# A change to a kernel

A Trainium2 kernel in raw Bass. Each change is traced through the code before it is run; then its result is given, and at the end why.

## The inputs

From the reference program:

~~~python
D_MODEL = 1024
BATCH = 1
SEQ = 256
DEPTH = 2
GRID_W = 64
CTX_LEN = 256
HEAD_DIM = 64
AXIS_DIM = HEAD_DIM // 2
ROPE_THETA = 10000.0
EPS = 1e-6
Q_BLOCK = 128
N_MOD = 6
GLA_HEADS = 4
GLA_DK = 64
GLA_DV = 128
GLA_GATE_RANK = 16
GLA_GATE_NORM = 16.0
GLA_CHUNK = 64
ATT_HEADS = 8
ATT_KV_HEADS = 2
SWA_HEADS = 16
SWA_KV_HEADS = 2
SWA_WINDOW = 128
MOE_GROUPS = 4
MOE_EXPERTS_PER_GROUP = 4
MOE_TOPK = 2
D_EXPERT = 256
EVEN_WIDTHS = (GLA_HEADS * GLA_DK, GLA_HEADS * GLA_DK, GLA_HEADS * GLA_DV, GLA_HEADS * GLA_DV,
               2 * GLA_GATE_RANK, ATT_HEADS * HEAD_DIM, ATT_KV_HEADS * HEAD_DIM, ATT_KV_HEADS * HEAD_DIM)
EVEN_IN = sum(EVEN_WIDTHS)
EVEN_MIX = GLA_HEADS * GLA_DV + ATT_HEADS * HEAD_DIM
ODD_Q = SWA_HEADS * HEAD_DIM
ODD_KV = SWA_KV_HEADS * HEAD_DIM
ODD_IN = ODD_Q + 2 * ODD_KV
ODD_MIX = ODD_Q
N_EVEN = (DEPTH + 1) // 2
N_ODD = DEPTH // 2
DEPTH_2 = 4
N_MIXERS = 4
RMS_EPS = 1e-6
NEG_INF = -1e30
TINY = 1e-30
A_HEADS = D_MODEL // HEAD_DIM
def setup_inputs(seed=0):
    out = dict(first_inputs(seed))
    for name, value in second_inputs(seed + 1).items():
        if name != "x":
            out[name + "_2"] = value
    return out
def setup_inputs(seed=0):
    import zlib
    import numpy as np
    out = dict(_drawn_inputs(seed))
    spreads = {}
    factors = {'norm_mix': 2.797,
     'gla_gate_b': 2.914,
     'gla_out_norm': 5.802,
     'att_q_norm': 8.0,
     'att_k_norm': 8.0,
     'swa_sink': 8.0,
     'swa_q_norm': 8.0,
     'swa_k_norm': 8.0,
     'router_group_b': 55.698,
     'router_expert_b': 18.489,
     'a_cmp_pos_k_2': 14.43,
     'b_sub_gain_2': 29.808,
     'norm_ffn': 3.551,
     'norm_post_2': 4.157}
    for name, (base, spread) in spreads.items():
        noise = np.random.default_rng([zlib.crc32(name.encode()), seed]).standard_normal(out[name].shape)
        drawn = base * np.exp(spread * noise) if base else spread * noise
        out[name] = jnp.asarray(drawn.astype(out[name].dtype))
    for name, factor in factors.items():
        out[name] = (out[name] * factor).astype(out[name].dtype)
    return out
~~~

## The kernel

This version passes the check below. Parts that the changes do not touch are left out, as marked.

~~~python
from contextlib import ExitStack
import numpy as np
import concourse.bass as bass
from concourse import mybir
F32 = mybir.dt.float32
F32R = mybir.dt.float32r
U32 = mybir.dt.uint32
ACT = mybir.ActivationFunctionType
ALU = mybir.AluOpType
AX = mybir.AxisListType
P = 128
S = 256
D = 1024
KT = D // P
LAT, CTX = 0, 1
NT = 2 * S // P
# ... lines 17 to 23 left out
HD = 64
QSCALE = HD ** -0.5
N_MOD = 6
# ... lines 27 to 37 stand in the diff
LAMBDA_INIT = 0.8 - 0.6 * float(np.exp(-0.3))
IN_BLOCKS = {2: 7, 3: 8, 4: 7, 5: 8}
# ... lines 40 to 54 left out
TILE_ORDER = tile_order(TILES)
# ... lines 56 to 59 left out
UNIT_ORDER = tile_order(UNITS)
# ... lines 61 to 67 left out
    at, out = 0, {}
# ... lines 69 to 72 left out
SMALL, N_SMALL = fields([
    ("cond", KT * 2), ("mod_b", 2 * 48), ("norm_mix", 2 * KT), ("norm_ffn", 2 * KT), ("norm_pre", 4 * KT),
    ("gate_b", 4), ("att_q", HD), ("att_k", HD), ("swa_q", HD), ("swa_k", HD), ("gla_norm", GLA_DV),
    ("sub_gain", 2 * HD), ("router_b", 2 * 20), ("sink", 16), ("lam", 4 * HD), ("pos_k", 16), ("pos_v", 16),
# ... lines 77 to 86 stand in the diff
    [("mod_early", 2 * MOD_EARLY), ("in0", 9 + 2 * MOD_BETWEEN), ("mod_late", 2 * (MOD_STEPS - MOD_EARLY - MOD_BETWEEN)), ("out0", 4),
     ("experts0", len(RING_CHUNKS)),
# ... lines 89 to 93 left out
def const_arrays():
    p = np.arange(P)
    t = np.arange(S).reshape(LT, P)
    k = np.arange(S)
    dist = t[:, :, None] - k[None, None, :]
    causal = np.where(dist >= 0, -dist, NEG)
    inv = (np.float32(10000.0) ** (-np.arange(0, 32, 2, dtype=np.float32) / np.float32(32))).astype(np.float32)
# ... lines 101 to 111 stand in the diff
    cd = t[:, :, None] - end[None, None, :]
    sl = np.array(alibi(16))
# ... lines 114 to 118 left out
    const = np.concatenate([np.eye(P), pack(causal), pack(rope), pick, pack(masks)], 1)
    before = (p[:, None] < p[None, :]).astype(np.float32)
# ... lines 121 to 151 left out
def host_layout(a):
# ... lines 153 to 186 left out
    for at in range(0, P, 32):
# ... lines 188 to 206 left out
    const, late, dilated = const_arrays()
# ... lines 208 to 212 left out
class Banks:
    def __init__(self, banks, full, free):
        self.banks, self.full, self.free = banks, full, free
        self.fills = self.drains = 0
    def take(self, pe):
        n = self.fills
        if n >= len(self.banks):
            pe.wait_ge(self.free, n - len(self.banks) + 1)
        self.fills += 1
        return self.banks[n % len(self.banks)]
    def drained(self, pe, fills=None):
        fills = self.fills if fills is None else fills
        if fills:
            pe.wait_ge(self.free, fills)
    def filled_bank(self, eng):
        self.drains += 1
        eng.wait_ge(self.full, self.drains)
        return self.banks[(self.drains - 1) % len(self.banks)]
class Seen:
    def __init__(self, eng):
        self.eng, self.count = eng, {}
    def next(self, semaphore, n=1):
        self.count[semaphore.name] = self.count.get(semaphore.name, 0) + n
        self.eng.wait_ge(semaphore, self.count[semaphore.name])
# ... lines 237 to 239 left out
def build_program(nc, d_x, d_ctx, d_w, d_small, d_post, d_const, d_late, d_dilated, d_out, layers=6):
    with ExitStack() as stack:
        def sb(name, *shape):
            return stack.enter_context(nc.sbuf_tensor(name, [P, *shape], F32))
        def sem(name):
            return stack.enter_context(nc.semaphore(name))
        def shared(dtype):
            return [nc.sbuf_tensor(f"{name}_{dtype.name}", [P, *shape], dtype)
                    for name, shape in (("x", (NT, D)), ("ring", (SLOTS, HALF)), ("hT", (KT * 2 * S,)),
                                        ("Z", (NT * 2336,)), ("mix", (NT, D)), ("arena", (8200,)))]
        bank = [stack.enter_context(nc.psum_tensor(f"bank{i}", [P, 512], F32)) for i in range(8)]
        with ExitStack() as zone:
            x, ring, hT_flat, Z, mix, arena = (zone.enter_context(t) for t in shared(F32))
# ... lines 253 to 259 stand in the diff
        scratch = sb("scratch", 1024)
        stat = sb("stat", 768)
# ... lines 262 to 283 left out
        def cn(name):
            lo, hi = CONST[name]
            return const[:, lo:hi]
# ... lines 287 to 293 stand in the diff
        band = late("band").rearrange("p (t k) -> p t k", t=LT)
        cmp_bias = late("cmp_bias").rearrange("p (t n) -> p t n", t=LT)
# ... lines 296 to 308 left out
        a_full, a_free = sem("a_full"), sem("a_free")
        s_full, s_free = sem("s_full"), sem("s_free")
        v_full, v_free = sem("v_full"), sem("v_free")
        masks_loaded = sem("masks_loaded")
# ... lines 313 to 319 left out
        sums_ready = sem("sums_ready")
# ... lines 321 to 326 left out
        x_ready = sem("x_ready")
        heads_ready = sem("heads_ready")
# ... lines 329 to 334 stand in the diff
        max_ready = sem("max_ready")
        probs_ready = sem("probs_ready")
# ... lines 337 to 340 left out
        pairs_full, pairs_free = sem("pairs_full"), sem("pairs_free")
# ... lines 342 to 358 left out
        dve_step = sem("dve_step")
# ... lines 360 to 375 left out
        A = Banks(bank[0:4], a_full, a_free)
        SC = Banks(bank[4:6], s_full, s_free)
        V = Banks(bank[6:8], v_full, v_free)
# ... lines 379 to 384 left out
        stick_sum = [arena[:, 5632 + 768 * b:6400 + 768 * b] for b in range(2)]
        stick_p = [hT_spare[:, 768 * b:768 * (b + 1)] for b in range(2)]
# ... lines 387 to 392 stand in the diff
        moe_at = {}
        zs = {0: Z[:, :].rearrange("p (t n) -> p t n", t=NT),
# ... lines 395 to 406 left out
        mod_rows_late = mix[:, 0:NT, 768:896]
        qT = ar(0, 1024).rearrange("p (f t) -> p f t", f=2)
# ... lines 409 to 414 stand in the diff
        kst = rows[:, 0:1024].rearrange("p (d f j k) -> p d f j k", d=2, f=2, j=2)
        state = rows[:, 1024:2048].rearrange("p (d f v) -> p d f v", d=2, f=2)
# ... lines 417 to 442 left out
        blk = [ar(4096 + 960 * b, 960).rearrange("p (l n) -> p l n", l=16) for b in range(2)]
# ... lines 444 to 462 left out
        head_ss = stat[:, 320:400]
# ... lines 464 to 504 left out
        def _(act):
            seen = Seen(act)
            def drain(*copies, func=ACT.Copy):
                b = A.filled_bank(act)
                for dst, src, scale, bias in copies:
                    f = func if bias is None else ACT.Identity
                    i = nc.scalar.activation(dst, src(b), f, scale=scale, bias=0.0 if bias is None else bias)
                i.then_inc(a_free, 1)
            mod_copies = [0]
            def mod_copy(rows, n=1):
                for _ in range(min(n, MOD_STEPS - mod_copies[0])):
                    mod_copies[0] += 1
                    act.wait_ge(mod_full, mod_copies[0])
                    nc.scalar.activation(rows, mod_bank[:, :].rearrange("p (j n) -> p j n", j=4), ACT.Copy).then_inc(mod_copied, 1)
            tables = [None]
            def log_exp():
                if tables[0] != "log_exp":
                    nc.scalar.preload_act_table_set("natural_log_exp_and_others")
                    tables[0] = "log_exp"
# ... lines 524 to 749 left out
            def first_layer(i):
# ... lines 751 to 786 left out
                def after(n, t):
                    whole["y", i, n, t] = A.drains
# ... lines 789 to 800 left out
                if i == 0:
# ... lines 802 to 806 left out
                    whole["gates2", 0] = A.drains
# ... lines 808 to 814 left out
                whole["gates2", i] = A.drains
                route_exps(i)
                chunk_high(STREAM["experts1"][0] + 1)
                grouped_experts()
            def gla():
# ... lines 820 to 846 stand in the diff
            def attention_heads(i):
                if i == 0:
                    q_features(aq, 4, NT, QSCALE)
                    for v in range(2):
                        drain((ak[:, v * 512:(v + 1) * 512], lambda b: b[:, :], 1.0, None))
                    for s in range(2):
                        keys = 512 if s == 0 else 256
                        n_u = LT * 8
                        for u in range(n_u + 2):
# ... lines 856 to 858 left out
                            if u < n_u:
                                seen.next(max_ready)
                                exp_probs(u, bank[2 + u % 4][:, 0:keys], p_ring[u % 3][:, 0:keys], s * 16 + u).then_inc(probs_ready, 1)
# ... lines 862 to 865 left out
                else:
                    for v in range(2):
                        drain((ak[:, v * 512:(v + 1) * 512], lambda b: b[:, :], 1.0, None))
                    q_features(aq, 8, LT, QSCALE)
                    n_u = LT * 16
                    for u in range(n_u + 2):
# ... lines 872 to 874 left out
                        if u < n_u:
                            seen.next(max_ready)
                            exp_probs(u, bank[2 + u % 4][:, :], p_ring[u % 3][:, 0:512], u, scale=head_rstd[:, root_of(u):root_of(u) + 1])
                            nc.scalar.activation(esink[:, u:u + 1], sm("sink")[:, u % 16:u % 16 + 1], ACT.Exp,
                                                 bias=nmax[:, u:u + 1]).then_inc(probs_ready, 1)
# ... lines 880 to 932 left out
            def sparse():
# ... lines 934 to 942 left out
                nc.scalar.activation(gates.rearrange("p (t n) -> p t n", t=LT), zs[2][:, :, 3584:3632], ACT.Exp,
                                     scale=-1.0).then_inc(cmp_out, 1)
# ... lines 945 to 1000 left out
                def head_sums(g):
                    act.wait_ge(head_values, g + 1)
                    for n in range(4):
                        at = slice(g % 2 * 512 + n * 2 * HD, g % 2 * 512 + (n + 1) * 2 * HD)
                        m = nc.scalar.activation(weighed[:, n * 2 * HD:(n + 1) * 2 * HD], mix[:, g // 2, at], ACT.Square,
                                                 accum_out=head_ss[:, 4 * g + n:4 * g + n + 1])
                    m.then_inc(sums_ready, 1)
# ... lines 1008 to 1059 left out
        def _(pe):
# ... lines 1061 to 1113 left out
            def mod_late(n):
                for _ in range(min(n, MOD_STEPS - mod_steps[0])):
                    mod_step(mod_rows_late)
# ... lines 1117 to 1216 left out
            def gate_row_products(i, T, which):
                for s in range(T // LT):
                    for h in range(2):
# ... lines 1220 to 1224 left out
                        m.then_inc(a_full, 1)
            def head_features(src, n_ft, T):
                per = 4 // T
                for j in range(n_ft // per):
                    b = A.take(pe)
                    for n in range(per):
                        for t in range(T):
                            i = nc.tensor.transpose(b[:, (n * T + t) * P:(n * T + t + 1) * P], src(t, j * per + n), ident)
                    i.then_inc(a_full, 1)
            def attend(n_u, score, turn, weigh, lag_events, lead=2, between=None, paired=False, turned=A, filler=DENSE, last=None,
# ... lines 1235 to 1238 left out
                for step in range(n_u + lead + 1):
# ... lines 1240 to 1256 left out
                    if step > lead:
                        turned.drained(pe, pT_at[step - lead - 1])
                        weigh(step - lead - 1)
            def turn_blocks(src, n, b):
                for j in range(n):
                    i = nc.tensor.transpose(b[:, j * P:(j + 1) * P], src[:, j * P:(j + 1) * P], ident)
# ... lines 1263 to 1280 stand in the diff
                        for f in range(2):
                            for odd in range(2):
                                r = slice(64 * odd, 64 * odd + 64)
                                o = (n * 2 + f) * P
                                i = nc.tensor.matmul(banks[odd][:, o:o + P], left(f)[r, keys], right(f)[r, queries],
                                                     start=True, stop=True)
                                if n == 1 and f == 1:
                                    i.then_inc(pairs_full, 1)
                for s in range(2):
                    at = [slice(s * S + j * P, s * S + (j + 1) * P) for j in range(2)]
# ... lines 1291 to 1339 stand in the diff
                                i = nc.tensor.matmul(b[:, h * P:(h + 1) * P], a[:, s, js, h, :],
                                                     z[:, 2 * s + js, 512 + h * P:512 + (h + 1) * P],
                                                     start=(s == CTX and h == 0 and js == 0), stop=(js == 1), skip_group_check=True)
# ... lines 1343 to 1345 left out
            def first_attention(i):
                if i == 0:
# ... lines 1348 to 1351 left out
                    A.drained(pe)
                    q4 = aq.rearrange("p (f t) -> p f t", f=4)
                    k4 = ak[:, 0:1024].rearrange("p (v t) -> p v t", v=2)
                    for s in range(2):
                        keys = 512 if s == 0 else 256
# ... lines 1357 to 1410 left out
            def ranks(i, T, n):
# ... lines 1412 to 1415 left out
                for d in range(1, T):
                    nc.tensor.matmul(b[:, n * d:n * T], dense[:, 0:P], picks[:, 0:n * (T - d)], start=False, stop=(d == T - 1),
                                     skip_group_check=True)
# ... lines 1419 to 1825 left out
            def stick():
# ... lines 1827 to 1838 left out
                def suffix(s):
                    seen.next(stick_soft)
                    for n in range(2):
                        b, soft = ST.banks[(2 * s + n) % 6], stick_sum[s % 2][:, 384 * n:384 * (n + 1)]
                        nc.tensor.matmul(b[:, 0:384], later_sum, soft, start=False, stop=False, skip_group_check=True)
                        nc.tensor.matmul(b[:, P:2 * P], whole_sum, soft[:, 2 * P:3 * P], start=False, stop=True,
                                         skip_group_check=True).then_inc(stick_summed, 1)
# ... lines 1846 to 1881 left out
        def _(dve):
            seen = Seen(dve)
            own = {}
            ve = nc.vector
            def signal(ins, semaphore):
                ins.then_inc(semaphore, 1)
                own[semaphore.name] = own.get(semaphore.name, 0) + 1
                return own[semaphore.name]
            def then(ins, semaphore=dve_step):
                dve.wait_ge(semaphore, signal(ins, semaphore))
# ... lines 1892 to 1933 left out
            def rows_low(t, name="project"):
                high, low = split_views(name, LT)
                for h in range(2):
                    at = (slice(None), slice(4 * h, 4 * h + 4), slice(t * P, (t + 1) * P))
                    dve.wait_ge(a_free, split_drains[features_split[0]])
# ... lines 1939 to 1941 left out
            def modulation(lo, hi, scaled):
# ... lines 1943 to 1945 left out
                for i, which in scaled:
                    col = 48 * i + (8, 32)[which]
# ... lines 1948 to 1950 left out
            def head_squares(src, H, d, at, last=False):
                then(ve.tensor_tensor(scratch2[:, 0:H * d], src, src, ALU.mult))
                then(ve.tensor_reduce(head_ss[:, at:at + H], scratch2[:, 0:H * d].rearrange("p (h d) -> p h d", h=H), AX.X, ALU.add),
                     sums_ready if last else dve_step)
# ... lines 1955 to 1960 left out
            def rotate(src, H, t, turned):
# ... lines 1962 to 1968 left out
                ve.tensor_tensor(x1, tmp[0], tmp[1], ALU.subtract)
                then(ve.tensor_tensor(x2, tmp[2], tmp[3], ALU.add))
# ... lines 1971 to 1978 stand in the diff
                    inv_root()
                scale_heads(z[:, t, 1536:2176], 10, HD, 10 * t)
                gain_heads(z[:, t, 1536:2048], 8, sm("att_q"))
                gain_heads(z[:, t, 2048:2176], 2, sm("att_k"))
                if t < LT:
                    rotate(z[:, t, 1536:2176], 10, t, mix[:, :, 0:512])
                n = twice(mix[:, t, 512:768], z[:, t, 2048:2176], 2)
                if t == NT - 1:
                    signal(n, heads_ready)
            def heads_second(first):
# ... lines 1989 to 1995 left out
                dve.wait_ge(a_free, whole["k", 1])
# ... lines 1997 to 2009 left out
                for half in range(2):
                    at = slice(512 * half, 512 * (half + 1))
                    for t in range(LT):
                        dve.wait_ge(a_free, whole["q", 1, half, t])
# ... lines 2014 to 2021 left out
                        dve.wait_ge(heads_ready if t == LT - 1 else dve_step, signal(m, heads_ready if t == LT - 1 else dve_step))
                    for t in range(LT):
# ... lines 2024 to 2029 stand in the diff
                        at = slice((2 * d + f) * 512, (2 * d + f + 1) * 512)
# ... lines 2031 to 2042 stand in the diff
                            n = ve.tensor_tensor_scan(cum[:, d, f, s, 1:S + 1], X[0][:, lo:lo + S], X[1][:, lo:lo + S], 0.0,
                                                      ALU.add, ALU.subtract)
                then(n)
                def halves(v, m):
                    w = v.rearrange("p g (b two m) -> p g b two m", two=2, m=m)
# ... lines 2048 to 2091 stand in the diff
                        signal(n, pairs_free)
                dve.wait_ge(pairs_free, own["pairs_free"])
                decayed(0)
# ... lines 2095 to 2125 stand in the diff
                    then(ve.tensor_copy(mix[:, t, 0:512], b[:, :]), v_free)
                    head_squares(mix[:, t, 0:512], 4, GLA_DV, 4 * t, t == NT - 1)
# ... lines 2128 to 2134 left out
            def attention_first():
                for s in range(2):
                    keys = 512 if s == 0 else 256
# ... lines 2138 to 2197 left out
            def routing(i, T):
                L = route[:, 0:20 * T].rearrange("p (t n) -> p t n", t=T)
                gl, el = L[:, :, 0:4], L[:, :, 4:20]
# ... lines 2201 to 2211 left out
                bias = sm("router_b")[:, 20 * i:20 * i + 20]
# ... lines 2213 to 2748 left out
        def _(pool):
# ... lines 2750 to 2805 left out
            if layers > 1:
                pool.wait_ge(gla_done, 1)
                pool.dma_start(phase[:, 0:N_LATE], d_late).then_inc(late_loaded, 16)
                pool.wait_ge(late_loaded, 16)
                nc.gpsimd.tensor_copy(earlier[:, :], late("before")).then_inc(earlier_ready, 1)
# ... lines 2811 to 2822 left out
            for i in range(2, layers):
# ... lines 2824 to 2837 left out
                if i == 2 and layers > 4:
                    pool.dma_start(rows[:, 0:N_DILATED], d_dilated).then_inc(dilated_loaded, 16)
        @block.sync
        def _(sp):
            n_early = SMALL["lam"][0]
# ... lines 2843 to 2855 stand in the diff
                                 post_row[:, :].unsqueeze(1).broadcast_to([P, TILES, D])).then_inc(sent_cleared, 16)
                slot = tenancy[n][0]
                if n >= SLOTS:
                    sp.wait_ge(*tenancy[n - SLOTS][1:])
                at = n if n < STREAM["experts0"][1] else n + AFTER_TILES if n < STREAM["experts1"][1] else n + AFTER_UNITS
                sp.dma_start(ring[:, slot, :], d_w[at]).then_inc(slot_full[slot], 16)
            def tile_loads():
                first = STREAM["experts0"][0]
                spare = {}
                def load_part(c):
                    part, j = TILE_ORDER[c]
                    if c >= M_SLOTS:
                        sp.wait_ge(tile_used, c - M_SLOTS + 1)
                    elif c < SLOTS:
                        sp.wait_ge(*tenancy[first + c - SLOTS][1:])
# ... lines 2871 to 2876 left out
                    sp.dma_start(tile_raw(c), src).then_inc(tile_full(c)[0], 16)
                def load_x(j):
                    if j < TILES:
                        if j >= 2:
                            sp.wait_ge(xt_full, 2 * (j - 1))
                        sp.dma_start(sent_x[j % 2], sent[j * P:(j + 1) * P, :]).then_inc(sent_loaded[j % 2], 16)
                for c in range(SLOTS):
                    load_part(c)
                sp.wait_ge(rows_sent, 16 * 2 * NT)
                sp.wait_ge(places_ready, 2)
# ... lines 2887 to 2897 left out
            def unit_loads():
# ... lines 2899 to 2901 left out
                def load_part(c):
                    part, u = UNIT_ORDER[c]
# ... lines 2904 to 2957 left out
~~~

## The check

Each version is built for the chip and then run in the instruction-level simulator with its race detector on. The run must end, and the outputs must be finite and agree with the reference within bounds. A version can fail by a data race, a semaphore race, a deadlock, NaN or inf, wrong values, a read of memory that it has not written, or a refusal by the build. The simulator fills memory that was never written with NaN and refuses most reads of bytes that still belong to an earlier tile. The race detector takes semaphore waits and drains, with what follows from them, as order. Queue order serves between TensorE's matmuls and transposes, except in the row-tile case below; on another engine it does not order a compute instruction's write after an earlier compute instruction's read, whatever the distance. It also counts as data races, when nothing orders them, two engines on one PSUM bank and 32-partition quadrant, reads included; two matmuls from different row tiles of one tiling mode into one bank and quadrant; and two Pool instructions in which different Q7 cores both read or both write the same 16 partitions, the cores being counted from each operand's start partition. A wait on an engine's compute instruction covers its earlier compute instructions. Most reads of SBUF or PSUM bytes last written under another tensor's name are refused, padding included.

## Change 1, to the kernel above

~~~diff
--- before.py
+++ after.py
@@ -27,11 +27,15 @@
 MOD_STEPS = 2 * N_MOD * D // 512
 MOD_EARLY = 2 * D // 512
 MOD_BETWEEN = 4
-MOD_GATES, MOD_START, MOD_LEVEL = 1, 2, 2
+MOD_GATES, MOD_START = 1, 2
+MOD_LEVELS = [1, 2, 2, 2, 2, 2, 2, 0]
 GLA_H, GLA_DK, GLA_DV = 4, 64, 128
 GLA_GATE_NORM = 16.0
 GATE_RANK = 16
-LEVELS = [128, 64, 32, 16, 8, 4, 2, 1]
+LEVELS = [64, 32, 16, 8, 4, 2, 1, 128]
+MASKED = [m for m in LEVELS if m < 64]
+PLAIN = [n for n, m in enumerate(LEVELS) if m >= 64]
+N_MASKS = len(MASKED) * P
 NE, NG, EPG = 16, 4, 4
 FE = 256
 CMP_N, CMP_L, CMP_ST = (S - 32) // 16 + 1, 32, 16
@@ -77,10 +81,10 @@
     ("router_w", 2 * KT * 20), ("lr_w", KT * 32), ("gl_w", KT * 48), ("gate_w", 2 * 256),
     ("w2_k", 2 * 128), ("w2_v", 2 * 64)])
 CONST, N_CONST = fields([("ident", P), ("causal", LT * S), ("rope", LT * 64), ("pick", 2),
-                         ("gla_masks", 2 * 7 * P)])
+                         ("gla_masks", N_MASKS)])
 LATE, N_LATE = fields([("band", LT * 512), ("cmp_bias", LT * 16 * CMP_N), ("cmp_valid", LT * CMP_N),
                        ("before", P), ("one", 1), ("iota", P), ("e128", NE), ("e15", NE), ("spare", 8), ("fold32", 20), ("fold64", 48)])
-PHASE = max(2 * 7 * P, N_LATE)
+PHASE = max(N_MASKS, N_LATE)
 DILATED, N_DILATED = fields([("dilated", 3 * LT * S), ("earlier_keys", P), ("later_sum", P), ("whole_sum", P),
                               ("dilated_q", 6)])
 STREAM, N_LOADS = fields(
@@ -101,11 +105,10 @@
     row, col = (np.arange(S) // 64).astype(np.float32), (np.arange(S) % 64).astype(np.float32)
     ang = np.stack([row[:, None] * inv, col[:, None] * inv], 1)
     rope = np.stack([np.cos(ang), np.sin(ang)], 1).reshape(LT, P, 64)
-    masks = np.zeros((2, 7, P, P))
-    for n, m in enumerate(LEVELS[1:]):
+    masks = np.zeros((len(MASKED), P, P))
+    for n, m in enumerate(MASKED):
         blk, right = p // (2 * m), (p // m) % 2
-        fwd = (blk[:, None] == blk[None, :]) & (right[:, None] == 0) & (right[None, :] == 1)
-        masks[0, n], masks[1, n] = fwd, fwd.T
+        masks[n] = (blk[:, None] == blk[None, :]) & (right[:, None] != right[None, :])
     band = np.zeros((LT, P, 512))
     band[:, :, :S] = np.where(np.abs(dist) <= 128, 0.0, NEG)
     end = CMP_ST * np.arange(CMP_N) + CMP_L - 1
@@ -253,7 +256,7 @@
         x_r, ring_low, hT_r, Z_r, mix_r, arena_r = (stack.enter_context(t) for t in shared(F32R))
         ring_high = stack.enter_context(nc.sbuf_tensor("ring_high", [P, SLOTS, HALF], F32R))
         rows = sb("rows", 2 * D)
-        const = sb("const", N_CONST - 2 * 7 * P)
+        const = sb("const", N_CONST - N_MASKS)
         phase = sb("phase", PHASE)
         small = sb("small", N_SMALL)
         post_row = sb("post_row", D)
@@ -287,7 +290,7 @@
         ident = cn("ident")
         causal = cn("causal").rearrange("p (t k) -> p t k", t=LT)
         rope = cn("rope").rearrange("p (t c a f) -> p t c a f", t=LT, c=2, a=2)
-        gla_masks = phase[:, 0:2 * 7 * P].rearrange("p (d l t) -> p d l t", d=2, l=7).bitcast(U32)
+        gla_masks = phase[:, 0:N_MASKS].rearrange("p (l t) -> p l t", t=P).bitcast(U32)
         def late(name):
             lo, hi = LATE[name]
             return phase[:, lo:hi]
@@ -329,6 +332,8 @@
         mix_ready = sem("mix_ready")
         z_act_ready = sem("z_act_ready")
         gate_in, gate_soft = sem("gate_in"), sem("gate_soft")
+        carry_full, carry_free = sem("carry_full"), sem("carry_free")
+        heads_squared = sem("heads_squared")
         expo_in, expo_out = sem("expo_in"), sem("expo_out")
         level_ready = sem("level_ready")
         gla_done = sem("gla_done")
@@ -387,6 +392,12 @@
         def root_of(u):
             return Q_ROOTS + 16 * (u % 16 // 8) + 8 * (u // 16) + u % 8
         G = Banks(bank[0:4], pairs_full, pairs_free)
+        CARRY = Banks(bank[6:8], carry_full, carry_free)
+        def pair_bank(eng, fill):
+            eng.wait_ge(pairs_full, fill + 1)
+            return bank[fill % 4]
+        def level_fill(n, s, odd):
+            return 4 + 4 * n + 2 * s + odd
         whole = {}
         split_drains = []
         tenancy = []
@@ -409,6 +420,7 @@
         kT = ar(1024, 1024).rearrange("p (f t) -> p f t", f=2)
         cum = ar(2048, 2056).rearrange("p (d f s t) -> p d f s t", d=2, f=2, s=2)
         X = [ar(4104 + 2048 * b, 2048) for b in range(2)]
+        X_carry = hT_flat[:, 2048:4096]
         lrT = rows[:, 0:512]
         att_same = hT_flat[:, 0:2048].rearrange("p (s j h t) -> p s j h t", s=2, j=2, h=4)
         att_other = hT_flat[:, 2048:4096].rearrange("p (s j h t) -> p s j h t", s=2, j=2, h=4)
@@ -820,27 +832,62 @@
                 for dst, scale in ((qT, QSCALE), (kT, 1.0)):
                     for f in range(2):
                         drain((dst[:, f, :], lambda b: b[:, :], scale, None))
+                log_exp()
+                for d in range(2):
+                    part = X[1][:, 1024 * d:1024 * (d + 1)]
+                    seen.next(gate_in)
+                    nc.scalar.activation(part, part, ACT.Exp).then_inc(gate_soft, 1)
+                    seen.next(gate_soft, 1 + d)
+                    nc.scalar.activation(part, part, ACT.Ln, bias=1.0).then_inc(gate_soft, 1)
                 mod_copy(mod_rows_late, MOD_GATES)
-                seen.next(gate_in)
-                log_exp()
-                nc.scalar.activation(X[1], X[1], ACT.Exp).then_inc(gate_soft, 1)
-                seen.next(gate_soft)
-                nc.scalar.activation(X[1], X[1], ACT.Ln, bias=1.0).then_inc(gate_soft, 1)
-                mod_copy(mod_rows_late)
-                for n in range(len(LEVELS) + 1):
+                act.wait_ge(a_free, whole["z", 0])
+                for t in range(NT):
+                    nc.scalar.activation(mix[:, t, 0:640], zs[0][:, t, 1536:2176], ACT.Square).then_inc(heads_squared, 1)
+                def exponent(xl):
                     seen.next(expo_in)
-                    nc.scalar.activation(X[n % 2], X[n % 2], ACT.Exp, scale=1.0 / GLA_GATE_NORM).then_inc(expo_out, 1)
-                    if n == 0:
-                        mod_copy(mod_rows_late, MOD_START - 1)
-                    if n >= 2:
-                        mod_copy(mod_rows_late, MOD_LEVEL)
-                for d in range(2):
-                    drain((kst[:, d].rearrange("p f j k -> p (f j k)"), lambda b: b[:, :], 1.0, None))
-                for d in range(2):
-                    drain(*[(state[64 * o:64 * o + 64, d].rearrange("p f (o v) -> p f o v", o=2)[:, :, o, :],
-                             lambda b, o=o: b[64 * o:64 * o + 64, :].rearrange("p (f o v) -> p f o v", f=2, o=2)[:, :, o, :], 1.0, None)
-                            for o in range(2)])
-                act.wait_ge(a_free, whole["z", 0])
+                    nc.scalar.activation(xl, xl, ACT.Exp, scale=1.0 / GLA_GATE_NORM).then_inc(expo_out, 1)
+                def quads(v):
+                    return v.rearrange("p (j h t) -> p j h t", j=2, h=2)
+                def near_pairs():
+                    for s in range(2):
+                        for odd in range(2):
+                            b = pair_bank(act, level_fill(0, s, odd))
+                            for o in range(2):
+                                keys, queries = slice(64 * o, 64 * o + 64), slice(64 - 64 * o, 128 - 64 * o)
+                                i = nc.scalar.activation(att_same[keys, s, :, odd::2, queries], quads(b[:, :])[keys, :, :, queries], ACT.Copy)
+                            i.then_inc(pairs_free, 1)
+                def far_pairs():
+                    for s in range(2):
+                        for odd in range(2):
+                            b = pair_bank(act, level_fill(len(LEVELS) - 1, s, odd))
+                            nc.scalar.activation(att_other[:, s, :, odd::2, :], quads(b[:, :]), ACT.Copy).then_inc(pairs_free, 1)
+                def carry_keys():
+                    for d in range(2):
+                        b = CARRY.filled_bank(act)
+                        nc.scalar.activation(kst[:, d].rearrange("p f j k -> p (f j k)"), b[:, :], ACT.Copy).then_inc(carry_free, 1)
+                def carry_state():
+                    for d in range(2):
+                        b = CARRY.filled_bank(act)
+                        for o in range(2):
+                            i = nc.scalar.activation(
+                                state[64 * o:64 * o + 64, d].rearrange("p f (o v) -> p f o v", o=2)[:, :, o, :],
+                                b[64 * o:64 * o + 64, :].rearrange("p (f o v) -> p f o v", f=2, o=2)[:, :, o, :], ACT.Copy)
+                        i.then_inc(carry_free, 1)
+                exponent(X[0])
+                mod_copy(mod_rows_late, 1)
+                exponent(X[1])
+                exponent(X_carry)
+                near_pairs()
+                mod_copy(mod_rows_late, MOD_START - 1)
+                exponent(X[0])
+                carry_keys()
+                mod_copy(mod_rows_late, MOD_LEVELS[0])
+                carry_state()
+                mod_copy(mod_rows_late, MOD_LEVELS[1])
+                for n in range(3, len(LEVELS)):
+                    exponent(X[n % 2])
+                    mod_copy(mod_rows_late, MOD_LEVELS[n - 1])
+                far_pairs()
                 for t in range(NT):
                     i = silu(zs[0][:, t, 1024:1536], zs[0][:, t, 1024:1536])
                 i.then_inc(z_act_ready, 1)
@@ -1263,18 +1310,19 @@
                 return i
             def gla():
                 z = zs[0]
-                for col in (0, 256):
-                    head_features(lambda t, f: z[:, t, col + f * P:col + (f + 1) * P], 2, NT)
-                A.drained(pe)
                 seen.next(mod_ready)
                 gw = sm("gate_w", "p (d n) -> p d n", d=2)
-                for d in range(2):
-                    if d == 1:
-                        mod_late(MOD_GATES)
+                def gate_products(d):
                     for f in range(2):
                         b = V.take(pe)
                         nc.tensor.matmul(b[:, :], gw[:, d, f * P:(f + 1) * P], lrT, start=True,
                                          stop=True).then_inc(v_full, 1)
+                gate_products(0)
+                for col in (0, 256):
+                    head_features(lambda t, f: z[:, t, col + f * P:col + (f + 1) * P], 2, NT)
+                gate_products(1)
+                mod_late(MOD_GATES)
+                A.drained(pe)
                 def pair_products(blocks):
                     banks = [G.take(pe) for _ in range(2)]
                     for n, (left, right, keys, queries) in enumerate(blocks):
@@ -1291,49 +1339,54 @@
                     pair_products([(lambda f: kT[:, f, :], lambda f: qT[:, f, :], sl, sl) for sl in at])
                 mod_late(MOD_START)
                 tile = [slice(0, P), slice(P, S)]
-                for n, m in enumerate(LEVELS):
+                def level(n):
                     seen.next(level_ready)
-                    xl = X[n % 2].rearrange("p (d f s t) -> p d f s t", d=2, f=2, s=2)
-                    def src(d, s):
-                        return lambda f: xl[:, d, f, s, :]
-                    if m == P:
-                        for s in range(2):
-                            pair_products([(src(d, s), src(d, s), tile[d], tile[1 - d]) for d in range(2)])
-                        continue
+                    if n in PLAIN or n - 1 in PLAIN:
+                        G.drained(pe)
+                    xl = X[n % 2].rearrange("p (w f s t) -> p w f s t", w=2, f=2, s=2)
+                    far = LEVELS[n] == P
+                    for s in range(2):
+                        pair_products([(lambda f: xl[:, 0, f, s, :], lambda f: xl[:, 1, f, s, :], tile[j], tile[1 - j if far else j])
+                                       for j in range(2)])
+                xi = X_carry.rearrange("p (w f t) -> p w f t", w=4, f=2)
+                def carried():
+                    seen.next(level_ready)
                     for d in range(2):
-                        for s in range(2):
-                            pair_products([(src(d, s), src(d, s), tile[j], tile[j]) for j in range(2)])
-                            if s == 1:
-                                mod_late(1)
+                        b = CARRY.take(pe)
+                        for f in range(2):
+                            for j in range(2):
+                                o = (f * 2 + j) * P
+                                i = nc.tensor.transpose(b[:, o:o + P], xi[:, d, f, j * P:(j + 1) * P], ident)
+                        i.then_inc(carry_full, 1)
+                    mod_late(MOD_LEVELS[1] - 1)
+                    for d in range(2):
+                        b = CARRY.take(pe)
+                        for f in range(2):
+                            for j in range(2):
+                                i = nc.tensor.matmul(b[:, f * 256:(f + 1) * 256], kst[:, d, f, j, :],
+                                                     z[:, 2 + j, 512 + f * 256:512 + (f + 1) * 256], start=(j == 0), stop=(j == 1))
+                        i.then_inc(carry_full, 1)
+                    mod_late(1)
+                    CARRY.drained(pe)
+                    out = [V.take(pe) for _ in range(2)]
+                    for j in range(2):
+                        for f in range(2):
+                            for d in range(2):
+                                nc.tensor.matmul(out[j][:, f * 256:(f + 1) * 256], xi[:, 2 + d, f, j * P:(j + 1) * P], state[:, d, f, :],
+                                                 start=(f == 0 and d == 0), stop=False, skip_group_check=True)
+                    return out
+                for n in range(len(LEVELS)):
+                    level(n)
+                    if n == 1:
+                        V.drained(pe)
+                        out = carried()
+                    else:
+                        mod_late(MOD_LEVELS[n])
                 mod_turn(mod_rows_late).then_inc(mod_turned, 1)
-                G.drained(pe)
-                seen.next(level_ready)
-                xi = X[len(LEVELS) % 2].rearrange("p (w f t) -> p w f t", w=4, f=2)
-                for d in range(2):
-                    b = A.take(pe)
-                    for f in range(2):
-                        for j in range(2):
-                            o = (f * 2 + j) * P
-                            i = nc.tensor.transpose(b[:, o:o + P], xi[:, d, f, j * P:(j + 1) * P], ident)
-                    i.then_inc(a_full, 1)
-                A.drained(pe)
-                for d in range(2):
-                    b = A.take(pe)
-                    for f in range(2):
-                        for j in range(2):
-                            i = nc.tensor.matmul(b[:, f * 256:(f + 1) * 256], kst[:, d, f, j, :],
-                                                 z[:, 2 + j, 512 + f * 256:512 + (f + 1) * 256], start=(j == 0), stop=(j == 1))
-                    i.then_inc(a_full, 1)
-                A.drained(pe)
-                V.drained(pe)
                 for s in range(2):
+                    G.drained(pe, G.fills - 2 * (1 - s))
                     for j in range(2):
-                        b = V.take(pe)
-                        if s == LAT:
-                            for f in range(2):
-                                for d in range(2):
-                                    nc.tensor.matmul(b[:, f * 256:(f + 1) * 256], xi[:, 2 + d, f, j * P:(j + 1) * P], state[:, d, f, :],
-                                                     start=(f == 0 and d == 0), stop=False, skip_group_check=True)
+                        b = out[j] if s == LAT else V.take(pe)
                         for h in range(GLA_H):
                             for js in range(2):
                                 a = att_same if js == j else att_other
@@ -1971,8 +2024,10 @@
             def twice(dst, src, H):
                 return ve.tensor_copy(dst.rearrange("p (h two d) -> p h two d", h=H, two=2),
                                       src.rearrange("p (h d) -> p h d", h=H).unsqueeze(2).broadcast_to([P, H, 2, HD]))
-            def heads_first_squares(t):
-                head_squares(zs[0][:, t, 1536:2176], 10, HD, 10 * t, t == NT - 1)
+            def head_sums(t):
+                dve.wait_ge(heads_squared, t + 1)
+                i = ve.tensor_reduce(head_ss[:, 10 * t:10 * t + 10], mix[:, t, 0:640].rearrange("p (h d) -> p h d", h=10), AX.X, ALU.add)
+                then(i, sums_ready if t == NT - 1 else dve_step)
             def heads_first(t):
                 z = zs[0]
                 if t == 0:
@@ -2024,6 +2079,7 @@
                         head_squares(z[:, t, at], 8, HD, Q_ROOTS + 16 * half + 8 * t, t == LT - 1)
             def gla():
                 dve.wait_ge(small_loaded, 32)
+                then(ve.memset(rows[:, 1024:2048], 0.0))
                 for d in range(2):
                     for f in range(2):
                         b = vbank()
@@ -2031,12 +2087,11 @@
                         bias = sm("gate_b")[:, 2 * d + f:2 * d + f + 1]
                         ve.tensor_scalar(X[0][:, at], b[:, :], bias, 0.0, ALU.add, ALU.min)
                         then(ve.tensor_scalar(X[1][:, at], b[:, :], bias, None, ALU.add), v_free)
-                        ve.scalar_tensor_tensor(X[1][:, at], X[0][:, at], 2.0, X[1][:, at], ALU.mult, ALU.subtract)
-                signal(ve.memset(cum[:, :, :, :, 0:1].rearrange("p d f s t -> p (d f s) t"), 0.0), gate_in)
-                ve.memset(rows[:, 1024:2048], 0.0)
-                dve.wait_ge(gate_in, own["gate_in"])
-                seen.next(gate_soft, 2)
+                        n = ve.scalar_tensor_tensor(X[1][:, at], X[0][:, at], 2.0, X[1][:, at], ALU.mult, ALU.subtract)
+                    signal(n, gate_in)
+                then(ve.memset(cum[:, :, :, :, 0:1].rearrange("p d f s t -> p (d f s) t"), 0.0))
                 for d in range(2):
+                    seen.next(gate_soft, 2)
                     for f in range(2):
                         for s in range(2):
                             lo = (2 * d + f) * 512 + s * S
@@ -2048,44 +2103,54 @@
                     return w[:, :, :, 0, :], w[:, :, :, 1, :]
                 def exponents(n):
                     m = LEVELS[n]
-                    xl = X[n % 2].rearrange("p (d g t) -> p d g t", d=2, g=4)
+                    if n > 1:
+                        dve.wait_ge(pairs_full, level_fill(n - 1, 0, 0))
+                    xl = X[n % 2].rearrange("p (w g t) -> p w g t", w=2, g=4)
                     for d in range(2):
                         c = cum[:, d].rearrange("p f s t -> p (f s) t")
                         mid = c[:, :, m:S + 1:2 * m]
                         mid = mid.unsqueeze(3).broadcast_to([P, 4, S // (2 * m), m])
                         el, er = halves(c[:, :, 1 - d:S + 1 - d], m)
-                        ol, orr = halves(xl[:, d], m)
-                        ve.tensor_tensor(ol, mid, el, ALU.subtract)
-                        i = ve.tensor_tensor(orr, er, mid, ALU.subtract)
+                        ve.tensor_tensor(halves(xl[:, d], m)[0], mid, el, ALU.subtract)
+                        i = ve.tensor_tensor(halves(xl[:, 1 - d], m)[1], er, mid, ALU.subtract)
                     signal(i, expo_in)
                 def decayed(n):
-                    m = LEVELS[n]
-                    xl = X[n % 2].rearrange("p (d g t) -> p d g t", d=2, g=4)
-                    q, k = (v.rearrange("p f (s t) -> p (f s) t", s=2) for v in (qT, kT))
                     seen.next(expo_out)
-                    for d in range(2):
-                        ol, orr = halves(xl[:, d], m)
-                        left, right = (k, q) if d == 0 else (q, k)
-                        ve.tensor_tensor(ol, ol, halves(left, m)[0], ALU.mult)
-                        i = ve.tensor_tensor(orr, orr, halves(right, m)[1], ALU.mult)
+                    ve.tensor_tensor(X[n % 2][:, 0:1024], X[n % 2][:, 0:1024], kT.rearrange("p f t -> p (f t)"), ALU.mult)
+                    signal(ve.tensor_tensor(X[n % 2][:, 1024:2048], X[n % 2][:, 1024:2048], qT.rearrange("p f t -> p (f t)"), ALU.mult),
+                           level_ready)
+                xi = X_carry.rearrange("p (w f t) -> p w f t", w=4, f=2)
+                def carry_exponents():
+                    for w, (d, s) in enumerate(((0, CTX), (1, CTX), (0, LAT), (1, LAT))):
+                        c = cum[:, d, :, s, :]
+                        el = c[:, :, 1 - d:S + 1 - d]
+                        if w in (0, 3):
+                            i = ve.tensor_tensor(xi[:, w], c[:, :, S:S + 1].broadcast_to([P, 2, S]), el, ALU.subtract)
+                        else:
+                            i = ve.tensor_copy(xi[:, w], el)
+                    signal(i, expo_in)
+                def carry_decayed():
+                    seen.next(expo_out)
+                    for w in range(4):
+                        by = kT[:, :, S:2 * S] if w < 2 else qT[:, :, 0:S]
+                        i = ve.tensor_tensor(xi[:, w], xi[:, w], by, ALU.mult)
                     signal(i, level_ready)
                 def quads(v):
                     return v.rearrange("p (j h t) -> p j h t", j=2, h=2)
-                def take_pairs(n, d):
+                def take_pairs(n):
+                    mask = gla_masks[:, MASKED.index(LEVELS[n])].unsqueeze(1).unsqueeze(1).broadcast_to([P, 2, 2, P])
                     for s in range(2):
                         for odd in range(2):
-                            b = G.filled_bank(dve)
-                            if n == 0:
-                                signal(ve.tensor_copy(att_other[:, s, :, odd::2, :], quads(b[:, :])), pairs_free)
-                            else:
-                                mask = gla_masks[:, d, n - 1].unsqueeze(1).unsqueeze(1).broadcast_to([P, 2, 2, P])
-                                signal(ve.copy_predicated(att_same[:, s, :, odd::2, :], mask, quads(b[:, :])), pairs_free)
+                            b = pair_bank(dve, level_fill(n, s, odd))
+                            i = ve.copy_predicated(att_same[:, s, :, odd::2, :], mask, quads(b[:, :]))
+                            signal(i, pairs_free)
+                    return i
                 dve.wait_ge(masks_loaded, 16)
                 dve.wait_ge(a_free, whole["z", 0])
                 exponents(0)
                 for s in range(2):
                     for odd in range(2):
-                        b = G.filled_bank(dve)
+                        b = pair_bank(dve, 2 * s + odd)
                         for j in range(2):
                             n = ve.scalar_tensor_tensor(att_same[:, s, j, odd::2, :], quads(b[:, :])[:, j], 2.0,
                                                         ident.unsqueeze(1).broadcast_to([P, 2, P]), ALU.mult, ALU.mult)
@@ -2095,31 +2160,21 @@
                 for n in range(len(LEVELS)):
                     if n + 1 < len(LEVELS):
                         exponents(n + 1)
-                    else:
-                        xi = X[len(LEVELS) % 2].rearrange("p (w f t) -> p w f t", w=4, f=2)
-                        for w, (d, s) in enumerate(((0, CTX), (1, CTX), (0, LAT), (1, LAT))):
-                            c = cum[:, d, :, s, :]
-                            el = c[:, :, 1 - d:S + 1 - d]
-                            if w in (0, 3):
-                                i = ve.tensor_tensor(xi[:, w], c[:, :, S:S + 1].broadcast_to([P, 2, S]), el, ALU.subtract)
-                            else:
-                                i = ve.tensor_copy(xi[:, w], el)
-                        signal(i, expo_in)
-                    take_pairs(n, 0)
+                    if n == 0:
+                        carry_exponents()
+                    if n in (1, 2):
+                        for t in range(2 * n - 2, 2 * n):
+                            head_sums(t)
+                    if 3 <= n < 6:
+                        heads_first(n - 3)
+                    if n not in PLAIN:
+                        take_pairs(n)
                     if n + 1 < len(LEVELS):
                         decayed(n + 1)
-                    if n > 0:
-                        take_pairs(n, 1)
-                    if n < NT:
-                        heads_first_squares(n)
-                    else:
-                        heads_first(n - NT)
-                seen.next(expo_out)
-                for w in range(4):
-                    by = kT[:, :, S:2 * S] if w < 2 else qT[:, :, 0:S]
-                    i = ve.tensor_tensor(xi[:, w], xi[:, w], by, ALU.mult)
-                signal(i, level_ready)
+                    if n == 1:
+                        carry_decayed()
                 signal(ve.memset(head_ss[:, 0:1], 0.0), gla_done)
+                heads_first(3)
                 modulation(4 * MOD_EARLY, 4 * MOD_STEPS, [(0, 1), (1, 0), (1, 1)])
                 for t in range(NT):
                     b = vbank()
@@ -2843,13 +2898,13 @@
             sp.dma_start(small[:, 0:n_early], d_small[:, 0:n_early]).then_inc(small_loaded, 16)
             sp.dma_start(x[:, 0:LT, :], d_x.rearrange("(t p) n -> p t n", p=P)).then_inc(x_loaded, 16)
             sp.dma_start(x[:, LT:NT, :], d_ctx.rearrange("(t p) n -> p t n", p=P)).then_inc(x_loaded, 16)
-            n_res = N_CONST - 2 * 7 * P
+            n_res = N_CONST - N_MASKS
             sp.dma_start(const[:, :], d_const[:, 0:n_res]).then_inc(const_loaded, 16)
             def load(n):
                 if n == STREAM["in0"][0] + SLOTS:
                     sp.dma_start(small[:, n_early:], d_small[:, n_early:]).then_inc(small_loaded, 16)
                 if n == STREAM["mod_late"][0]:
-                    sp.dma_start(phase[:, 0:2 * 7 * P], d_const[:, n_res:N_CONST]).then_inc(masks_loaded, 16)
+                    sp.dma_start(phase[:, 0:N_MASKS], d_const[:, n_res:N_CONST]).then_inc(masks_loaded, 16)
                 if n == STREAM["out0"][0] + SLOTS:
                     sp.wait_ge(post_cleared, 1)
                     sp.dma_start(sent.rearrange("(j p) n -> p j n", p=P),
~~~

### Trace

1. The hunks in order.
- Constants: `LEVELS` now runs 64…1 then 128. `MASKED` has 6 entries, `PLAIN`=[0,7], `N_MASKS`=768, and `MOD_LEVELS` replaces `MOD_LEVEL`.
- Fields, `PHASE`, `const_arrays`, `const` and `gla_masks`: six symmetric masks replace 2×7.
- Semaphores: `carry_full`, `carry_free` and `heads_squared` are added.
- Banks: `CARRY` on banks 6-7, plus `pair_bank` and `level_fill` over banks 0-3.
- `X_carry` = `hT_flat[:, 2048:4096]`, the bytes of `att_other`.
- ScalarE `gla`: gates in two halves, squares into `mix[:, t, 0:640]`, exponents, near and far pair copies, carry copies.
- TensorE `gla`: the first gate products move ahead, each level is one set of products, and `carried()` runs after level 1.
- VectorE: `head_sums`, an early memset of `rows`, new `exponents`, `decayed`, `carry_exponents`, `carry_decayed`, `take_pairs`, and a reordered loop.
- Sync: the mask load has a new size.

2. Masks and space. `MASKED` is [32,16,8,4,2,1], so `masks` is (6,128,128) and 768 columns. `N_LATE` is 1024+480+30+128+1+128+16+16+8+20+48 = 1899, which also exceeded the old 1792, so `PHASE` is unchanged. `const` keeps its resident size. `pack` is left out, but it already takes the three-dimensional `causal`. No growth in SBUF shows here.

3. Do the level products compute the same pairs? In `exponents`, d=0 writes the left half of w=0 and the right half of w=1; d=1 writes the left half of w=1 and the right half of w=0. `decayed` multiplies w=0 by `kT` and w=1 by `qT`. A left key with a right query therefore uses d=0, and a right key with a left query uses d=1. The mask `right[:, None] != right[None, :]` selects both. For m=128, `tile[1 - j if far else j]` pairs opposite tiles. The arithmetic holds.

4. Modulation counts. `MOD_STEPS` is 24, with 4 early and 4 between, leaving 16. TensorE issues 1+2+1+(1+1)+5·2 = 16. ScalarE copies 1+1+1+1+2+5·2 = 16. The counts agree.

5. Gate semaphores. ScalarE waits `gate_in` 1, increments `gate_soft` to 1, waits 1, and increments to 2. For d=1 it waits `gate_in` 2, makes 3, waits `seen.next(gate_soft, 2)` = 3, and makes 4. VectorE waits 2, then 4. This matches.

6. `pairs_free` now has two incrementing engines. VectorE makes 1-4 on the initial pairs. At level 0 `G.drained(pe)` waits 4, then ScalarE's `near_pairs` makes 5-8. Level 1 drains at 8 before VectorE makes 9. Level 7 drains at 32 before ScalarE's `far_pairs`. Each change of incrementing engine lies behind a drain, so this closes. It also orders ScalarE's and VectorE's writes to `att_same`.

7. Reuse of `X[n % 2]`. `exponents(n)` for n>1 waits `level_fill(n - 1, 0, 0)` = 4n, the count after level n-2's last fill. For n=2 that is 8, so level 0 has been read. The next write cannot precede the matmuls' reads.

8. Which value of `expo_out` does each VectorE wait meet? The expo_in signals are: before the loop, `exponents(0)` = 1; trip 0, `exponents(1)` = 2, then `carry_exponents()` = 3; trip 1, `exponents(2)` = 4. ScalarE runs in that order: `exponent(X[0])`, `exponent(X[1])`, `exponent(X_carry)`, `near_pairs()`, a `mod_copy`, `exponent(X[0])`. So `expo_out` 3 means X_carry is ready and 4 means X[0] for level 2 is ready.
VectorE waits by `seen.next(expo_out)`: `decayed(0)` waits 1; trip 0's `decayed(1)` waits 2. Trip 1 runs `exponents(2)`, `head_sums(0)`, `head_sums(1)`, `take_pairs(1)`, then `decayed(n + 1)`, and only then `if n == 1: carry_decayed()`. Therefore `decayed(2)` waits 3 and `carry_decayed` waits 4: the two are crossed.

9. Does another wait order `decayed(2)` after ScalarE's fourth exponent? `decayed(2)` reads and writes `X[0][:, 0:1024]` and `X[0][:, 1024:2048]`, while ScalarE's fourth exponent does the same in place. `head_sums` waits `heads_squared`, incremented before the first exponent. `take_pairs(1)` waits for level 1's fills on TensorE; these rest on `G.drained(pe)` = 8, which is ScalarE's `near_pairs`. That stands before the fourth exponent in ScalarE's order, so it covers nothing later. The `expo_in` signal of `exponents(2)` orders only the start of the exponent. Nothing orders the two engines' accesses to X[0].

10. Does the reader side show the same crossing? TensorE takes `level_ready` 1 in `level(0)`, 2 in `level(1)`, 3 in `carried()` (called when `n == 1`) and 4 in `level(2)`. VectorE's third signal comes from `decayed(2)` and its fourth from `carry_decayed()`. `carried()` is thus released by level 2's signal and transposes `xi[:, 0]` while `carry_decayed` may be multiplying the same `X_carry` bytes. `carry_decayed` waits only for `expo_out` 4, so no wait separates it from TensorE's reads. This is a second unordered pair on SBUF. The Trainium skill's overview states that engines run independently and synchronize only through semaphores, and that unsynchronized access to the same memory is a hazard.

11. Could it deadlock first? `decayed(2)` has 3 as soon as ScalarE finishes X_carry. The fourth exponent needs only `expo_in` 4, `near_pairs` needs level 0's fills, and `mod_copy` needs TensorE steps issued ahead of level 0's end. The counts all arrive, so execution reaches the fault.

12. Remaining places. CARRY on banks 6-7 is entered after `V.drained(pe)`; the second pair of takes waits `carry_free` 1 and 2, which also covers `kst`; `CARRY.drained` at 4 covers `state`. `out[j]` starts once per bank with f=0, d=0, and f=1 overwrites cleared bits, as the PSUM page of the Trainium skill describes. `far_pairs` overwrites X_carry's bytes only after level 7's fills, later than `carried()` on TensorE. `gla_done` moves before `heads_first(3)`, but follows the last mask read in `take_pairs(6)`.
`gate_products(0)` now reads `lrT` ahead of `A.drained(pe)`. The lines that write `lrT` are left out, so that order stays undecided.

13. Weighing. The masks, counts, bank sharing and level algebra hold. The crossed pair of `decayed(2)` and `carry_decayed()` against ScalarE's exponent order and TensorE's `level(1)`, `carried()`, `level(2)` order leaves X[0] unordered between VectorE and ScalarE, and then X_carry between VectorE and TensorE. Both are missing orders on every schedule. Wrong values would be a consequence, but the race detector should meet the X[0] accesses first. The forecast is a data race.

Verdict before the run: it fails with a data race (chance of passing: 3 in 100).

### Result

The version failed with a data race.

~~~text
RaceCondition: Single-core race (core 0)
READ(arena_float32) without proper synchronization with prior op WRITE(arena_float32) which is Activation instruction #99, but this READ is only synchronized with Activation instructions through #98.
Prior Instruction I-231 : ACT Activation wait:S[expo_in]>=4 out=[dt.float32@arena_float32_set+4104:[[8200, 128], [1, 2048]]] in=[dt.float32@arena_float32_set+4104:[[8200, 128], [1, 2048]], 0, 0.0625, 0] func=ActivationFunctionType.Exp  update:S[expo_out]++1
Current Instruction I-12225 : DVE TensorTensor wait:S[expo_out]>=3 out=[dt.float32@arena_float32_set+4104:[[8200, 128], [1, 1024]]] in=[dt.float32@arena_float32_set+4104:[[8200, 128], [1, 1024]], dt.float32@arena_float32_set+1024:[[8200, 128], [1, 1024]]] op=AluOpType.mult 
~~~

## Trying a fix

Steps 8 and 9 found this: the message's DVE TensorTensor is `decayed(2)`, waiting `expo_out` 3 although Activation #99, the Exp at `arena` 4104 (X[0]), releases only 4. Calling `carry_decayed()` before `decayed(n + 1)` restores ScalarE's order and cures step 10's crossed `level_ready` as well.

~~~diff
--- before.py
+++ after.py
@@ -2170,8 +2170,8 @@
                     if n not in PLAIN:
                         take_pairs(n)
+                    if n == 1:
+                        carry_decayed()
                     if n + 1 < len(LEVELS):
                         decayed(n + 1)
-                    if n == 1:
-                        carry_decayed()
                 signal(ve.memset(head_ss[:, 0:1], 0.0), gla_done)
                 heads_first(3)
~~~

`carry_decayed()` now takes `expo_out` 3 and signals `level_ready` 3 for `carried()`; `decayed(2)` takes 4 and signals 4 for `level(2)`. Both totals stay 9. No cycle appears: the third exponent needs only `expo_in` 3, the fourth only 4 and level 0's fills. The remaining risk is a later fault hidden so far, in the shared banks 6-7, `mix`, or left-out lines, but the printed waits cover those uses. Chance of passing: 88 in 100.

The patched version passed the check.

The pass confirms that the swap removes the reported race and that no fault it hid fails the check; the patched version was not run on a chip. The patch cures the fault and gives up no part of the change. Anywhere between `decayed(1)` and `decayed(2)` would match the counts.

The forecast's "needs only `expo_in` 3" is false: in ScalarE's order `mod_copy(mod_rows_late, 1)` stands before the third exponent. `mod_copy(mod_rows_late, MOD_START - 1)` likewise precedes the fourth, and each copy waits `mod_full`. The printed waits cannot speak for the left-out lines either; for those only the pass does.

## Why change 1 failed

The rule comes from the code: a count is met by the producer's order, so where each wait asks for one more, the n-th wait on a shared counter guards only work that rests on the first n increments.

Before the change one chain used these counters. Each trip but the last signalled one set of exponents and took one, and the carry exponents came in the last trip, with their product after the loop, so the two orders could not cross.

A chip would likely be harmed (not run). The Trainium skill's overview says the engines run independently and synchronize only through semaphores, so X[0] could be multiplied before its exponential, and `carried()` could transpose X_carry before its product.

The trace in hindsight. Step 8 decided it by listing ScalarE's `expo_out` order beside VectorE's waits, and step 9 found no other ordering. Among the counts, the modulation sums (16 and 16), the `pairs_full` wait of 8 for `exponents(2)`, the `pairs_free` drains at 4, 8 and 32, and `N_LATE` = 1899 all recount.

The second pair, in step 10, follows from the same misplaced call. The run stopped at the first pair, so no message shows the second. The patched version does not have it, because `carry_decayed()` now makes the third `level_ready`.

Step 12 left `lrT` undecided because its writer is left out. The patch does not touch that line, and the patched version passed the check.

To carry over. When a change interleaves a second chain of work on a counted semaphore that other work already uses, list the producer's increments and the consumer's waits in issue order and check that each wait's count reaches the increment its work needs, for every such semaphore along the chain (here `expo_in`, `expo_out` and `level_ready`).
